# A change to a kernel

A Trainium2 kernel in raw Bass. Each change is traced through the code before it is run; then its result is given, and at the end why.

## The inputs

From the reference program:

~~~python
D_MODEL = 2048
BATCH = 1
SEQ = 512
DEPTH = 1
MIX_W = D_MODEL
ATT_W = MIX_W // 2
HEAD_DIM = 128
N_ATT_HEADS = ATT_W // HEAD_DIM
CONV_W = MIX_W // 4
CONV_TAPS = 3
POOL_W = MIX_W - ATT_W - CONV_W
POOL_WINDOWS = (2, 4, 8, 16)
POOL_GROUP = POOL_W // len(POOL_WINDOWS)
Q_BLOCK = 128
LN_EPS = 1e-5
DEEPNORM_ALPHA = (2 * DEPTH) ** 0.25
DEEPNORM_BETA = (8 * DEPTH) ** -0.25
IN_WIDTHS = (ATT_W, ATT_W, ATT_W, ATT_W, N_ATT_HEADS,
             CONV_W, CONV_W, CONV_W, CONV_W, POOL_W, POOL_W)
IN_W = sum(IN_WIDTHS)
IN_SPLITS = tuple(sum(IN_WIDTHS[:i + 1]) for i in range(len(IN_WIDTHS) - 1))
CHUNK = 64
D_MIX = D_MODEL
ATTN_WIDTH = D_MIX // 2
SSD_WIDTH = D_MIX - ATTN_WIDTH
ATTN_HEAD_DIM = 128
ATTN_Q_HEADS = ATTN_WIDTH // ATTN_HEAD_DIM
ATTN_KV_HEADS = 2
ROPE_THETA = 500000.0
ROPE_PARTIAL_DIV = 4
IDX_HEADS = 16
IDX_HEAD_DIM = 64
IDX_TOPK_MAX = 256
SSD_HEAD_DIM = 64
SSD_HEADS = SSD_WIDTH // SSD_HEAD_DIM
SSD_GROUPS = 4
SSD_STATE = 128
SSD_CONV = 4
def setup_inputs(seed=0):
    out = dict(first_inputs(seed))
    for name, value in second_inputs(seed + 1).items():
        if name != "x":
            out[name + "_2"] = value
    return out
def setup_inputs(seed=0):
    import zlib
    import numpy as np
    out = dict(_drawn_inputs(seed))
    spreads = {}
    factors = {'pool_scale': 4.027, 'conv_b_2': 8.0, 'd_skip_2': 2.692, 'ln_b_2': 5.569}
    for name, (base, spread) in spreads.items():
        noise = np.random.default_rng([zlib.crc32(name.encode()), seed]).standard_normal(out[name].shape)
        drawn = base * np.exp(spread * noise) if base else spread * noise
        out[name] = __import__('jax').numpy.asarray(drawn.astype(out[name].dtype))
    for name, factor in factors.items():
        out[name] = (out[name] * factor).astype(out[name].dtype)
    return out
~~~

## The kernel

This version passes the check below. Parts that the changes do not touch are left out, as marked.

~~~python
from contextlib import ExitStack, contextmanager
import concourse.bass as bass
from concourse import mybir
import numpy as np
P = 128
S = 512
D = 2048
QB = S // P
KT = D // P
UNIT = 1024
UK = UNIT // P
HEADS = 8
SSD_HEADS = 16
# ... lines 14 to 22 left out
T_HEAD1 = 1
T_CONV = T_HEAD1 + 4 * HEADS
T_POOL = T_CONV + 4 * 4
T_BACK1 = T_POOL + 2 * 4
T_MISC = T_BACK1 + 16
T_SSD = T_MISC + 1
# ... lines 29 to 31 left out
T_BACK2 = T_HEAD2 + 2 * HEADS
# ... lines 33 to 37 left out
BACK_TILES = 16
X_CUTS = [(0, 2), (2, 4), (4, 8), (8, 12), (12, KT)]
PC = {}
# ... lines 41 to 45 left out
class Steps:
    def __init__(self, eng, sem):
        self.eng, self.sem, self.n, self.off = eng, sem, 0, 0
    def __call__(self, ins):
        ins.then_inc(self.sem, 1)
# ... lines 51 to 53 left out
    def loop(self, start, end, per):
        n0 = self.n
        with self.eng.Fori(start, end) as i:
            self.off = (i - start) * per
            yield i
            assert self.n - n0 == per, (self.n - n0, per)
        self.off = 0
        self.n = n0 + per * (end - start)
def at(i, n=1):
# ... lines 63 to 74 stand in the diff
        def sem(name):
            return ctx.enter_context(nc.semaphore(name))
        planes_hi = sb("planes_hi", [P, KT, S], fp32r)
# ... lines 78 to 90 left out
        bias = sb("bias", [P, QB, S])
        probs = sb("probs", [P, QB, S])
        probsT = sb("probsT", [P, QB, S])
        wide = sb("wide", [P, D])
        rope_q = sb("rope_q", [P, 2, S])
        ident = sb("ident", [P, P])
        upper = sb("upper", [P, P])
        last_row = sb("last_row", [P, P])
        ones = sb("ones", [P, P])
        par = sb("par", [P, NPAR])
        cumT = sb("cumT", [SSD_HEADS, S])
        cumN = sb("cumN", [P, QB, 16])
        dtN = sb("dtN", [P, QB, 16])
        wN = sb("wN", [P, QB, 16])
        ecumN = sb("ecumN", [P, QB, 16])
        widxN = sb("widxN", [P, QB, 16])
        chunk_decay = sb("chunk_decay", [P, QB, 16])
# ... lines 108 to 112 left out
        rstd = sb("rstd", [P, QB, 2])
        top8 = sb("top8", [P, QB, 8])
# ... lines 115 to 121 stand in the diff
        gamma1 = [kT[:, 0, :], kT[:, 1, :], rope_q[:, 0, :], rope_q[:, 1, :]]
        beta1 = [vN[:, 0, :, :].rearrange("p j n -> p (j n)"), vN[:, 1, :, :].rearrange("p j n -> p (j n)"), qT, vT]
# ... lines 124 to 130 left out
        def row(r):
# ... lines 132 to 136 left out
        XBC = [probs, feats]
        Z = [[probsT[:, 0, :], probsT[:, 1, :]], [feats[:, 4, :], feats[:, 5, :]]]
        LB = [tmp[:, :], probsT[:, 2, :]]
        EB = [probsT[:, 3, :], qT[:, :]]
# ... lines 141 to 143 left out
        banks = [ctx.enter_context(nc.psum_tensor(f"bank{i}", [P, S], fp32)) for i in range(8)]
        ACC, B, O, M = banks[0:2], banks[2:6], banks[6], banks[7]
        SETS = [B, [ACC[1], ACC[0], O, M]]
        BACK_SETS = [SETS, SETS[::-1]]
        TURNED = [B, B, [O, M, B[0], B[1]], [B[2], B[3], O, M]]
        SCORES = [[B[1], B[2], B[3]], [B[0], O, M]]
        raw_loaded = [sem(f"raw_loaded{s}") for s in range(4)]
        hi_ready, lo_ready, unit_used = sem("hi_ready"), sem("lo_ready"), sem("unit_used")
# ... lines 152 to 157 left out
        consts, waits_passed = sem("consts"), sem("waits_passed")
        plane_hi, planes_ready = sem("plane_hi"), sem("planes_ready")
# ... lines 160 to 166 stand in the diff
        gate_exp, feat_done = sem("gate_exp"), sem("feat_done")
        v_turned, v_ready = sem("v_turned"), sem("v_ready")
# ... lines 169 to 173 left out
        rest_normed, rows_summed = sem("rest_normed"), sem("rows_summed")
        rows_turned, rows_stored = sem("rows_turned"), sem("rows_stored")
# ... lines 176 to 182 stand in the diff
        k_roped, q_roped = sem("k_roped"), sem("q_roped")
# ... lines 184 to 248 left out
        def _(pe):
            def mm(o, a, b, start=True, stop=True):
                return nc.tensor.matmul(o, a, b, start=start, stop=stop)
# ... lines 252 to 254 left out
            def project_first():
                pe.wait_ge(first_ready, 2)
                for e in range(KT):
# ... lines 258 to 264 left out
                    if k == UK - 1:
                        fg_last.then_inc(unit_used, 1)
# ... lines 267 to 269 left out
                last.then_inc(unit_used, 2)
            def project(tile, acc_before, planes_cut=None, between=None):
                m, p = tile
                if acc_before is not None:
                    pe.wait_ge(acc_taken, acc_before)
                for u in range(2):
                    s = 2 * p + u
                    pe.wait_ge(lo_ready, 4 * m + s - 3)
                    for k in range(UK):
                        e = u * UK + k
                        if planes_cut is not None:
                            pe.wait_ge(planes_ready, planes_cut(e))
                        hi, lo = w_hi[:, s, P * k:P * k + P], w_lo[:, s, P * k:P * k + P]
                        mm(ACC[p][:, :], hi, planes_hi[:, e, :], e == 0, False)
                        mm(ACC[p][:, :], hi, planes_lo[:, e, :], False, False)
                        last = mm(ACC[p][:, :], lo, planes_hi[:, e, :], False, e == KT - 1)
# ... lines 286 to 309 stand in the diff
                    n = P * (i + 1)
                    mm(B[i][:, 0:n], qT[:, P * i:n], kT[:, g, 0:n]).then_inc(scores_done, 1)
# ... lines 312 to 317 left out
            def head_pv(a, g, dst=O):
                pe.wait_ge(probsT_ready, a + 1)
                for j in range(QB):
                    last = mm(dst[:, P * j:S], vN[:, g, j, :], probsT[:, j, P * j:S], j == 0, j == QB - 1)
                last.then_inc(pv_done, 1)
            def turn_v(dst, src):
# ... lines 324 to 341 stand in the diff
                pe.wait_ge(cum_ready, 1)
                for i in range(QB):
                    last = turn(O[:, 8 * i:8 * i + 8], cumT[0:HEADS, P * i:P * i + P])
                last.then_inc(cum_turned, 1)
# ... lines 346 to 352 stand in the diff
                attn_start1(a)
                project(tile_at(T_HEAD1, 4 * h), first - 1)
                project(tile_at(T_HEAD1, 4 * h + 1), first)
# ... lines 356 to 362 stand in the diff
            project(tile_at(T_CONV, 1), T_CONV)
# ... lines 364 to 371 left out
            def pool_window(g):
                pe.wait_ge(pool_in, 4 - g)
                mm(O[:, :], poolw[:, g, :], tmp[:, :]).then_inc(pool_done, 1)
# ... lines 375 to 379 left out
            def back_products(blk, db, n, s, k, r):
                e, rows, o = BACK_ORDER[blk][n], slice(P * r, P * r + P), BACK_SETS[blk][db % 2][r][:, :]
# ... lines 382 to 417 left out
            def turn_rows(r):
# ... lines 419 to 424 left out
                for b in range(4):
                    if r == 1:
                        pe.wait_ge(planes_ready, 32 + b + 1)
                    if r == 2 and b >= 2:
                        pe.wait_ge(planes_ready, 32 + 4 + b - 1)
                    if r == 3:
                        pe.wait_ge(planes_ready, 32 + 4 + b + 3)
                    for k in range(4):
                        last = turn(TURNED[r][b][:, P * k:P * k + P], feats[:, 4 * r + b, P * k:P * k + P])
                    last.then_inc(rows_turned, 1)
            project_back(0, T_BACK1, {0: lambda: pool_window(0)},
# ... lines 436 to 450 stand in the diff
                        last = turn(M[:, c:c + 16], src[:, P * i:P * i + P])
                last.then_inc(prep_turned, 1)
            def spread_decay():
                pe.wait_ge(prep_ready, 1)
                mm(O[:, 0:64], last_row[:, :], ecumN[:, :, :].rearrange("p c h -> p (c h)")).then_inc(decay_spread, 1)
            def idx_scores(t):
                pe.wait_ge(idx_roped, t + 1)
                for i in range(1, QB):
# ... lines 459 to 461 left out
                    for half in range(2):
# ... lines 463 to 465 left out
                        mm(SCORES[half][i - 1][:, 0:n], QI[t][lanes, P * i:n], k_idx[lanes, 0:n]).then_inc(idx_scored, 1)
            def ssd_tile(n):
                project(tile_at(T_SSD, n), T_SSD + n - SK - 1)
# ... lines 469 to 474 stand in the diff
                last.then_inc(ssd_mm, 1)
                for src, dst in ((0, B[3]), (2, O), (3, M)):
# ... lines 477 to 482 left out
            def ssd_states(g):
                pe.wait_ge(ssd_vec, VEC_STEPS * g + 3)
                for c in range(QB - 1):
                    dst = (B[3] if c < 2 else O)[:, 256 * (c % 2):256 * (c % 2) + 256]
                    last = mm(dst, vT[:, P * c:P * c + P], states[:, c, :])
                last.then_inc(ssd_mm, 1)
            def ssd_spread(g, r):
                pe.wait_ge(ssd_vec, VEC_STEPS * g + (4, 6, 10, 13)[r])
                mm([M, O][r % 2][:, :], ones[0:SSD_HEADS, :], gT[0:SSD_HEADS, :]).then_inc(ssd_mm, 1)
            def ssd_head(g, r):
                pe.wait_ge(ssd_vec, VEC_STEPS * g + (10, 13, 15, 16)[r])
                lanes = slice(64 * (r % 2), 64 * (r % 2) + 64)
                dst, L, E = B[1 + r // 2], LB[r % 2], EB[r % 2]
# ... lines 496 to 501 left out
            def ssd_squares(g):
                pe.wait_ge(ssd_vec, VEC_STEPS * g + 17)
                mm(M[:, :], ones[:, :], LB[0], True, False)
                mm(M[:, :], ones[:, :], LB[1], False, True).then_inc(ssd_mm, 1)
            for it in range(GROUPS + 1):
# ... lines 507 to 510 left out
                    ssd_squares(g - 1)
# ... lines 512 to 529 stand in the diff
                if g >= 0:
# ... lines 531 to 546 left out
            pe.wait_ge(acc_taken, T_KV + 4 - SK)
# ... lines 548 to 569 left out
        def _(act):
            step = Steps(act, act_steps)
            def signal(ins, s, value):
                ins.then_inc(s, 1)
                act.wait_ge(s, value)
# ... lines 575 to 577 left out
            def round_unit(m, s):
                act.wait_ge(unit_used, 4 * m + s - 3)
                act.wait_ge(raw_loaded[s], 16 * m if s < 2 else 16 * (m + 1))
                signal(nc.scalar.activation(w_hi[:, s, :], raw[:, s, :], ACT.Copy), hi_ready, 4 * m + s - 3)
            def turn_round(tile, end=False):
                m, p = tile
                if not end:
                    for u in range(2):
                        round_unit(m + 1, 2 * p + u)
            def take(tile, dst, count):
                m, p = tile
                act.wait_ge(unit_used, 4 * m + 2 * p + 2)
# ... lines 590 to 592 left out
            def head_exps(a):
                for i in range(QB):
                    n = P * (i + 1)
                    act.wait_ge(logits_ready, 4 * a + i + 1)
# ... lines 597 to 604 stand in the diff
            signal(nc.scalar.activation(fg_w[:, :, 0:HEADS], fg_raw, ACT.Copy), first_hi, 1)
            for c, (k0, k1) in enumerate(X_CUTS):
# ... lines 607 to 617 left out
            act.wait_ge(unit_used, 2)
            signal(nc.scalar.activation(xs, M[0:HEADS, :], ACT.Identity,
                                        bias=par[0:HEADS, PC["b_f"]:PC["b_f"] + 1]), acc_taken, 1)
            act.wait_ge(fg_turn, 1)
            step(nc.scalar.activation(ls, ls, ACT.Exp))
            signal(nc.scalar.activation(ls, ls, ACT.Ln, bias=1.0), fg_turn, 2)
            for j, dst in enumerate((qT[:, :], kT[:, 0, :], vT[:, :], gT[:, :])):
# ... lines 625 to 634 stand in the diff
                    if j == 3:
                        act.wait_ge(feat_done, h)
# ... lines 637 to 639 left out
            def conv_tiles(j):
                for k, dst in enumerate((qT[:, :], kT[:, 0, :], vT[:, :], gT[:, :])):
                    t = tile_at(T_CONV, k, j, 4)
                    turn_round(t)
                    if k == 0:
                        act.wait_ge(feat_done, HEADS + j)
                    take(t, dst, T_CONV + 4 * j + k + 1)
                exp_gate(HEADS + j + 1)
            for k, dst in enumerate((qT[:, :], kT[:, 0, :], vT[:, :], gT[:, :])):
                t = tile_at(T_CONV, k)
                turn_round(t)
                if k == 3:
                    act.wait_ge(feat_done, HEADS)
                take(t, dst, T_CONV + k + 1)
            exp_gate(HEADS + 1)
            act.wait_ge(feat_done, HEADS)
# ... lines 656 to 658 left out
            for n in range(4):
                for k, dst in enumerate((gT[:, :], padded[:, 16:16 + S])):
# ... lines 661 to 666 stand in the diff
                    if k == 0:
                        exp_gate(HEADS + 4 + n + 1)
# ... lines 669 to 675 stand in the diff
                        act.wait_ge(feat_done, 16 * (blk + 1))
                    cut_hi(BACK_ORDER[blk][n], 16 + 32 * blk + n + 1)
# ... lines 678 to 687 left out
                if blk:
                    for db in range(4):
                        cols = slice(S * db, S * db + S)
                        act.dma_start(gamma1[db][:, :], ln1[0:1, cols].to_broadcast([P, S])).then_inc(ln1_loaded[db], 16)
                        act.dma_start(beta1[db][:, :], ln1[1:2, cols].to_broadcast([P, S])).then_inc(ln1_loaded[db], 16)
                    act.dma_start(gamma, ln2[0:1, :].to_broadcast([P, D])).then_inc(ln_loaded, 16)
                    act.dma_start(beta, ln2[1:2, :].to_broadcast([P, D])).then_inc(ln_loaded, 16)
# ... lines 695 to 716 left out
                            .then_inc(rows_stored, 16)
# ... lines 718 to 733 stand in the diff
                def store_z(r):
                    act.wait_ge(rest_scaled, r + 1)
                    act.dma_start(h_rows[P * r:P * r + P, :], row(r)).then_inc(rows_stored, 16)
# ... lines 737 to 753 left out
                else:
                    for r in range(QB):
                        root(r)
                        scale_rows(r, norm_part(r, 0))
# ... lines 758 to 770 stand in the diff
            signal(nc.scalar.activation(R[1], R[1], ACT.Ln, bias=1.0), prep_turn, 2)
# ... lines 772 to 774 left out
            def ssd_tile(it, k):
# ... lines 776 to 780 left out
                if it == GROUPS:
                    if k == 0:
                        act.wait_ge(feat_done, 16 + 2 * (it - 1))
# ... lines 784 to 832 left out
            act.wait_ge(feat_done, 16 + 2 * GROUPS)
# ... lines 834 to 851 left out
            t = tile_at(T_HEAD2, 1)
# ... lines 853 to 870 stand in the diff
            step = Steps(dve, dve_steps)
            def signal(ins, s, value):
                ins.then_inc(s, 1)
                dve.wait_ge(s, value)
            def stt(o, a, scalar, b, op0, op1):
                return V.scalar_tensor_tensor(out=o, in0=a, scalar=scalar, in1=b, op0=op0, op1=op1)
            def waited():
                dve.sem_inc(waits_passed, 1)
            def col(name, i=0):
                return par[:, at(PC[name] + i)]
# ... lines 881 to 883 left out
            def cut_lo(k, value):
                dve.wait_ge(plane_hi, value)
                signal(V.tensor_sub(planes_lo[:, k, :], feats[:, k, :], planes_hi[:, k, :].bitcast(fp32)),
                       planes_ready, value)
# ... lines 888 to 901 stand in the diff
                    dve.wait_ge(scores_done, 4 * a + i + 1)
                    step(stt(probs[:, i, 0:n], B[i][:, 0:n], -SCALE, bias[:, i, 0:n], MULT, ADD))
# ... lines 904 to 908 left out
            def head_scale(a):
                for i in range(QB):
                    n = P * (i + 1)
                    dve.wait_ge(probs_ready, 4 * a + i + 1)
                    step(V.reciprocal(rinv[:, i:i + 1], rowsum[:, i:i + 1]))
                    signal(V.tensor_scalar(probs[:, i, 0:n], probs[:, i, 0:n], rinv[:, i:i + 1], None, MULT),
                           probs_scaled, 4 * a + i + 1)
            def head_take_turned(a):
                dve.wait_ge(probs_turned, a + 1)
                for j in range(QB):
                    ins = V.tensor_copy(probsT[:, j, P * j:S], B[j][:, P * j:S])
# ... lines 920 to 923 left out
            def head_finish(a, tile, count, src=O):
                dve.wait_ge(pv_done, a + 1)
                signal(V.tensor_mul(feats[:, at(tile), :].rearrange("p a n -> p (a n)"), src[:, :], gate[:, :]),
                       feat_done, count)
# ... lines 928 to 946 left out
            dve.wait_ge(unit_used, 2)
# ... lines 948 to 954 left out
            step(stt(xs, xs, 0.0, ls, MIN, SUB))
# ... lines 956 to 962 stand in the diff
                logit_bias(a)
                head_softmax(a)
                head_gate(a + 1)
# ... lines 966 to 972 stand in the diff
            head_softmax(a)
# ... lines 974 to 993 left out
            for n, g in enumerate((3, 2, 1, 0)):
# ... lines 995 to 1001 stand in the diff
                    dst = bufs[lev % 2]
                    sh = 1 << lev
                    step(V.tensor_add(dst[:, 16:16 + S], src[:, 16:16 + S], src[:, 16 - sh:16 - sh + S]))
                    src = dst
# ... lines 1006 to 1017 stand in the diff
                               MULT, ADD), rows_taken, 16 * blk + 4 * db + r + 1)
# ... lines 1019 to 1033 left out
                def row_done(r):
                    if r < QB - 1:
                        dve.wait_ge(rows_summed, (QB - 1) * blk + r + 1)
                    else:
                        dve.wait_ge(unit_used, 2 * (first + 16))
                    take_rows(3, r)
                    signal(V.bn_aggr(mv[:, r, :], stats[:, r, :, :]), var_ready, 4 * blk + r + 1)
                def scale_rest(r):
# ... lines 1042 to 1053 stand in the diff
                        dve.wait_ge(plane_hi, n)
                        signal(V.tensor_sub(planes_lo[:, 4 * b:4 * b + 4, P * r:P * r + P],
# ... lines 1056 to 1058 left out
                def finish_resid(db):
                    dve.wait_ge(resid_loaded[db % 2], 16 * (2 * blk + db // 2 + 1))
# ... lines 1061 to 1065 left out
                for db in range(3):
                    finish_resid(db)
                    dve.wait_ge(unit_used, 2 * (first + 4 * db + 4))
# ... lines 1069 to 1099 left out
            SK = BACK_TILES
            def rope(dst, src, lanes, table, mask, ins_signal, value, scratch):
# ... lines 1102 to 1105 left out
                ins = V.tensor_add(dst[0:lanes, :], dst[0:lanes, :], scratch[0:lanes, :])
                if ins_signal is None:
                    step(ins)
                else:
# ... lines 1110 to 1116 stand in the diff
            signal(stt(R[1], R[0], -1.0, R[0], MULT, MIN), prep_turn, 1)
            step(V.tensor_copy(R[3], gT[96:112, :]))
# ... lines 1119 to 1127 left out
            for c in range(QB):
                chunk, end = slice(P * c, P * c + P), P * c + P - 1
                ins = V.tensor_scalar(R[1][:, chunk], cumT[:, chunk], -1.0, cumT[:, end:end + 1], MULT, ADD)
                if c < QB - 1:
                    step(ins)
                else:
# ... lines 1134 to 1149 stand in the diff
                if it == GROUPS:
                    rope(QI[k], QI[k], P, rope_i, swap8, idx_roped, k + 1, padded[:, 16:16 + S])
                    return
                if k < 4:
                    dst = XBC[it % 2][:, k, :]
                    ch = 4 * it + k
                    step(V.tensor_scalar(dst, padded[:, 16:16 + S], col("conv_w2", 4 * ch + 3), col("conv_b2", ch), MULT, ADD))
                    for c in (2, 1, 0):
                        ins = stt(dst, padded[:, 13 + c:13 + c + S], col("conv_w2", 4 * ch + c), dst, MULT, ADD)
# ... lines 1159 to 1162 left out
                else:
                    dst = Z[it % 2][k - 4]
# ... lines 1165 to 1167 left out
            def ssd_rows(g):
# ... lines 1169 to 1171 left out
                for t, src in ((0, O), (1, M)):
                    dve.wait_ge(ssd_mm, mm0 + 3 + t)
                    for col_of, dst in ((dtN, xdt), (wN, states)):
                        for h in range(2):
                            d = dst[:, :, P * t + 64 * h:P * t + 64 * h + 64]
                            x = src[:, :].rearrange("p (c f) -> p c f", c=QB)[:, :, 64 * h:64 * h + 64]
                            ins = V.tensor_mul(d, x, col_of[:, :, at(4 * g + 2 * t + h)].to_broadcast([P, QB, 64]))
# ... lines 1179 to 1185 left out
            def segments(g, r, value):
                for c in range(QB):
                    chunk = slice(P * c, P * c + P)
                    ins = stt(LB[r % 2][:, chunk], [M, O][r % 2][:, chunk], cumN[:, c, at(4 * g + r)], upper[:, :], SUB, ADD)
# ... lines 1190 to 1193 left out
            def operands(g, r, value):
                dve.wait_ge(ssd_exp, EXP_STEPS * g + 2 * r + 2)
                L, E = LB[r % 2], EB[r % 2]
# ... lines 1197 to 1210 left out
            def ssd_gated(g):
                dve.wait_ge(ssd_mm, MM_STEPS * g + 13)
                for t in range(2):
# ... lines 1214 to 1216 left out
                    ins = V.tensor_mul(sq, z, z)
# ... lines 1218 to 1226 left out
            for it in range(GROUPS + 1):
# ... lines 1228 to 1251 left out
                if it == 1:
                    dve.wait_ge(rope_i_loaded, 16)
                    rope(k_idx, k_idx, 64, rope_i, swap8, None, 0, bias[:, 0, :])
# ... lines 1255 to 1267 stand in the diff
                    operands(g, 2, 15)
# ... lines 1269 to 1273 left out
            def sum_scores(t):
                for i in range(1, QB):
                    for half in range(2):
# ... lines 1277 to 1280 left out
                        if t == 0 and half == 0:
                            ins = V.tensor_scalar(bias[:, i, 0:w], relu, wi, None, MULT)
                        else:
                            ins = stt(bias[:, i, 0:w], relu, wi, bias[:, i, 0:w], MULT, ADD)
# ... lines 1285 to 1294 left out
            for r in range(TOPK // 8):
                for i in range(1, QB):
# ... lines 1297 to 1299 left out
                    V.max(top8[:, i, :], bias[:, i, 0:n]).then_inc(keys_found, 1)
                for i in range(1, QB):
                    n = P * (i + 1)
                    dve.wait_ge(keys_found, 3 * r + i)
                    V.match_replace(bias[:, i, 0:n], top8[:, i, :], bias[:, i, 0:n], TAKEN).then_inc(keys_taken, 1)
# ... lines 1305 to 1311 left out
            dve.wait_ge(acc_taken, T_KV - SK + 2)
            rope(kT[:, 0, :], kT[:, 0, :], P, rope_q, swap16, None, 0, padded[:, 16:16 + S])
            rope(kT[:, 1, :], kT[:, 1, :], P, rope_q, swap16, k_roped, 1, padded[:, 16:16 + S])
            def rope_head(h):
# ... lines 1316 to 1339 stand in the diff
def rope_table(rows, cols):
    rot = cols // 4
    half = rot // 2
# ... lines 1343 to 1423 left out
~~~

## The check

Each version is built for the chip and then run in the instruction-level simulator with its race detector on. The run must end, and the outputs must be finite and agree with the reference within bounds. A version can fail by a data race, a semaphore race, a deadlock, NaN or inf, wrong values, a read of memory that it has not written, or a refusal by the build. The simulator fills memory that was never written with NaN and refuses most reads of bytes that still belong to an earlier tile.

## Change 1, to the kernel above

~~~diff
--- before.py
+++ after.py
@@ -63,12 +63,14 @@
     return bass.ds(i, n)
 def tile_at(first, n, i=0, per=0):
     return (first + n) // 2 + i * (per // 2), (first + n) % 2
-BACK_ORDER = [list(range(12)) + [15, 14, 13, 12], list(range(8, 16)) + list(range(8))]
+BACK_ORDER = [list(range(12)) + [15, 14, 13, 12], list(range(4)) + list(range(8, 16)) + list(range(4, 8))]
+EARLY = 4
 def block_kernel(nc, x_t, x_rows, w_fg, stream, params, pool_w, ln1, ln2, rope_idx, rope_qk, out):
     fp32, fp32r = mybir.dt.float32, mybir.dt.float32r
     ACT, ALU, AX = mybir.ActivationFunctionType, mybir.AluOpType, mybir.AxisListType.X
     MULT, ADD, SUB, MIN, MAX = ALU.mult, ALU.add, ALU.subtract, ALU.min, ALU.max
     h_rows = nc.dram_tensor("h_rows", [S, D], fp32, kind="Internal").ap()
+    cum_dram = nc.dram_tensor("cum_dram", [HEADS, S], fp32, kind="Internal").ap()
     with ExitStack() as ctx:
         def sb(name, shape, dt=fp32):
             return ctx.enter_context(nc.sbuf_tensor(name, shape, dt))
@@ -115,7 +117,7 @@
         ea = sb("ea", [SSD_HEADS, 1])
         sqrt_table = sb("sqrt_table", [P, 1])
         causal = rope_q[:, 1, :]
-        cum_row = rope_q[0:SSD_HEADS, 0, :]
+        cum_rows = rope_q[:, 0, :]
         poolw = probsT[:, 0, :].rearrange("p (g d) -> p g d", g=4)
         gamma = probsT[:, :, :].rearrange("p a b -> p (a b)")
         beta = wide[:, :]
@@ -160,7 +162,7 @@
         act_steps, dve_steps, pool_steps = sem("act_steps"), sem("dve_steps"), sem("pool_steps")
         fg_turn = sem("fg_turn")
         cum_ready, cum_turned = sem("cum_ready"), sem("cum_turned")
-        cum_row_ready, cum_spread = sem("cum_row_ready"), sem("cum_spread")
+        cum_stored, cum_loaded = sem("cum_stored"), sem("cum_loaded")
         scores_done, logits_ready = sem("scores_done"), sem("logits_ready")
         probs_ready, probs_scaled = sem("probs_ready"), sem("probs_scaled")
         probs_turned, probsT_ready, pv_done = sem("probs_turned"), sem("probsT_ready"), sem("pv_done")
@@ -176,7 +178,7 @@
         rest_scaled, act_scaled, bank_scaled = sem("rest_scaled"), sem("act_scaled"), sem("bank_scaled")
         ln1_loaded = [sem(f"ln1_loaded{db}") for db in range(4)]
         prep_turn, prep_turned = sem("prep_turn"), sem("prep_turned")
-        prep_ready, decay_spread = sem("prep_ready"), sem("decay_spread")
+        prep_ready, decay_spread, decay_taken = sem("prep_ready"), sem("decay_spread"), sem("decay_taken")
         idx_roped, idx_scored, idx_summed = sem("idx_roped"), sem("idx_scored"), sem("idx_summed")
         relu_done = sem("relu_done")
         keys_found, keys_taken = sem("keys_found"), sem("keys_taken")
@@ -286,24 +288,24 @@
                     last.then_inc(unit_used, 1)
                     if u == 0 and between is not None:
                         between()
-            def project_half(tile, half, acc_before=None):
+            def project_part(tile, row, rows, acc_before=None):
                 m, p = tile
                 if acc_before is not None:
                     pe.wait_ge(acc_taken, acc_before)
-                tokens = slice(256 * half, 256 * half + 256)
+                tokens = slice(P * row, P * (row + rows))
                 for u in range(2):
                     s = 2 * p + u
-                    if half == 0:
+                    if row == 0:
                         pe.wait_ge(lo_ready, 4 * m + s - 3)
                     for k in range(UK):
                         e = u * UK + k
                         if e % 4 == 0:
-                            pe.wait_ge(planes_ready, 32 + 4 * (2 * half + 1) + e // 4 + 1)
+                            pe.wait_ge(planes_ready, 32 + 4 * (row + rows - 1) + e // 4 + 1)
                         hi, lo = w_hi[:, s, P * k:P * k + P], w_lo[:, s, P * k:P * k + P]
                         mm(ACC[p][:, tokens], hi, planes_hi[:, e, tokens], e == 0, False)
                         mm(ACC[p][:, tokens], hi, planes_lo[:, e, tokens], False, False)
                         last = mm(ACC[p][:, tokens], lo, planes_hi[:, e, tokens], False, e == KT - 1)
-                    if half == 1:
+                    if row + rows == QB:
                         last.then_inc(unit_used, 1)
             def head_scores(g):
                 for i in range(QB):
@@ -324,18 +326,16 @@
                 for j in range(QB):
                     last = turn(dst[:, P * j:P * j + P], src[:, P * j:P * j + P])
                 last.then_inc(v_turned, 1)
-            def turn_and_spread(h):
+            def turn_head_v(h):
                 pe.wait_ge(acc_taken, T_HEAD1 + 4 * h + 3)
                 turn_v(M, vT)
-                pe.wait_ge(cum_row_ready, h + 1)
-                if h:
-                    pe.wait_ge(feat_done, h)
-                mm(O[:, :], ones[0:HEADS, :], cum_row[0:HEADS, :]).then_inc(cum_spread, 1)
             def attn_start1(a):
                 pe.wait_ge(acc_taken, T_HEAD1 + 4 * a + 2)
                 head_scores(0)
             def attn_pv1(a):
                 pe.wait_ge(v_ready, a + 1)
+                if a:
+                    pe.wait_ge(feat_done, a)
                 head_pv(a, 0)
             pe.wait_ge(consts, 1)
             def turn_cum():
@@ -346,7 +346,7 @@
             project_first()
             project(tile_at(T_HEAD1, 1), None)
             project(tile_at(T_HEAD1, 2), 2, between=turn_cum)
-            project(tile_at(T_HEAD1, 3), 3, between=lambda: turn_and_spread(0))
+            project(tile_at(T_HEAD1, 3), 3, between=lambda: turn_head_v(0))
             for h in range(1, HEADS):
                 a = h - 1
                 first = T_HEAD1 + 4 * h
@@ -356,7 +356,7 @@
                 head_turn(a)
                 project(tile_at(T_HEAD1, 4 * h + 2), first + 1)
                 attn_pv1(a)
-                project(tile_at(T_HEAD1, 4 * h + 3), first + 2, between=lambda: turn_and_spread(h))
+                project(tile_at(T_HEAD1, 4 * h + 3), first + 2, between=lambda: turn_head_v(h))
             a = HEADS - 1
             attn_start1(a)
             project(tile_at(T_CONV, 0), T_CONV - 1)
@@ -436,15 +436,17 @@
                          {(2, 0): lambda: turn_rows(0), (3, 2): lambda: turn_rows(1)})
             SK = BACK_TILES
             pe.wait_ge(rows_taken, 14)
-            project_half(tile_at(T_MISC, 0), 0, T_MISC - SK - 1)
+            project_part(tile_at(T_MISC, 0), 0, 1, T_MISC - SK - 1)
             turn_rows(2)
-            project_half(tile_at(T_SSD, 0), 0)
+            project_part(tile_at(T_SSD, 0), 0, 1)
+            project_part(tile_at(T_MISC, 0), 1, 1)
             turn_rows(3)
-            project_half(tile_at(T_MISC, 0), 1)
-            project_half(tile_at(T_SSD, 0), 1)
+            project_part(tile_at(T_SSD, 0), 1, 1)
+            project_part(tile_at(T_MISC, 0), 2, 2)
+            project_part(tile_at(T_SSD, 0), 2, 2)
             def prepare():
                 pe.wait_ge(prep_turn, 5)
-                srcs = [cumT[:, :]] + [probs[0:SSD_HEADS, k, :] for k in range(4)]
+                srcs = [cumT[:, :]] + [bias[0:SSD_HEADS, k, :] for k in range(4)]
                 for k, src in enumerate(srcs):
                     for i in range(QB):
                         c = 64 * k + 16 * i
@@ -469,6 +471,8 @@
             def ssd_turn(g):
                 xbc = XBC[g % 2]
                 pe.wait_ge(silu_done, 6 * g + 4)
+                if g == 0:
+                    pe.wait_ge(decay_taken, 1)
                 for c in range(QB):
                     chunk = slice(P * c, P * c + P)
                     last = mm(B[0][:, chunk], xbc[:, 0, chunk], xbc[:, 1, chunk])
@@ -512,18 +516,18 @@
                 if g >= 0:
                     ssd_turn(g)
                 ssd_tile(6 * it + 1)
-                if g < 0:
-                    prepare()
-                else:
+                if g >= 0:
                     ssd_states(g)
                     ssd_spread(g, 0)
                 ssd_tile(6 * it + 2)
                 if g < 0:
-                    spread_decay()
+                    prepare()
                 else:
                     ssd_spread(g, 1)
                 ssd_tile(6 * it + 3)
-                if g >= 0:
+                if g < 0:
+                    spread_decay()
+                else:
                     ssd_head(g, 0)
                     ssd_spread(g, 2)
                 ssd_tile(6 * it + 4)
@@ -597,8 +601,15 @@
                     signal(nc.scalar.activation(probs[:, i, 0:n], probs[:, i, 0:n], ACT.Exp, bias=nmax[:, i:i + 1],
                                                 scale=-1.0, accum_out=rowsum[:, i:i + 1]),
                            probs_ready, 4 * a + i + 1)
+            def load_cum_row(a):
+                act.dma_start(cum_rows, cum_dram[a:a + 1, :].to_broadcast([P, S])).then_inc(cum_loaded, 16)
             def cut_hi(k, value):
                 signal(nc.scalar.activation(planes_hi[:, k, :], feats[:, k, :], ACT.Copy), plane_hi, value)
+            def cut_early(blk, first):
+                act.wait_ge(unit_used, 2 * first - 1)
+                act.wait_ge(feat_done, 24 * blk + EARLY)
+                for n in range(EARLY):
+                    cut_hi(BACK_ORDER[blk][n], 16 + 32 * blk + n + 1)
             act.dma_start(par[:, :], params).then_inc(par_loaded, 16)
             act.wait_ge(fg_zeroed, 1)
             act.wait_ge(fg_loaded, 16)
@@ -625,10 +636,16 @@
                 t = tile_at(T_HEAD1, j)
                 turn_round(t)
                 take(t, dst, T_HEAD1 + j + 1)
-            act.wait_ge(cum_ready, 1)
+                if j == 1:
+                    act.wait_ge(cum_ready, 1)
+                    act.dma_start(cum_dram, cumT[0:HEADS, :]).then_inc(cum_stored, 16)
+                if j == 2:
+                    act.wait_ge(cum_stored, 16)
+                    load_cum_row(0)
             exp_gate(1)
-            with step.loop(1, HEADS, 0) as h:
+            for h in range(1, HEADS):
                 head_exps(h - 1)
+                load_cum_row(h)
                 for j, dst in enumerate((qT[:, :], kT[:, 0, :], vT[:, :], gT[:, :])):
                     t = tile_at(T_HEAD1, j, h, 4)
                     turn_round(t)
@@ -661,6 +678,8 @@
                     t = tile_at(T_POOL, 2 * n + k)
                     if 2 * n + k < 7:
                         turn_round(t)
+                    else:
+                        cut_early(0, T_BACK1)
                     if k == 0:
                         act.wait_ge(feat_done, HEADS + 4 + n)
                     take(t, dst, T_POOL + 2 * n + k + 1)
@@ -669,7 +688,7 @@
             def back_and_norm(blk, first, rows_in, after_cut):
                 act.wait_ge(unit_used, 2 * first)
                 act.wait_ge(feat_done, 16 * blk + 15)
-                for n in range(KT):
+                for n in range(EARLY, KT):
                     if n == KT - 1:
                         turn_round(tile_at(first, 0))
                         turn_round(tile_at(first, 1))
@@ -718,16 +737,16 @@
                 def cut_turned(r):
                     for b in range(4):
                         n, bank = 4 * r + b + 1, TURNED[r][b]
-                        if b < 2:
+                        if b < 3:
                             act.wait_ge(rows_turned, n)
                             for k in range(4):
                                 cols, e = bank[:, P * k:P * k + P], 4 * b + k
                                 ins = nc.scalar.activation(cols, cols, ACT.Identity,
                                                            bias=par[:, PC["ln1_b"] + e:PC["ln1_b"] + e + 1],
                                                            scale=par[:, PC["ln1_g"] + e:PC["ln1_g"] + e + 1])
-                            signal(ins, act_scaled, 2 * r + b + 1)
+                            signal(ins, act_scaled, 3 * r + b + 1)
                         else:
-                            act.wait_ge(bank_scaled, 2 * r + b - 1)
+                            act.wait_ge(bank_scaled, r + 1)
                         signal(nc.scalar.activation(
                             planes_hi[:, 4 * b:4 * b + 4, P * r:P * r + P],
                             bank[:, :].rearrange("p (k n) -> p k n", k=4), ACT.Copy), plane_hi, 32 + n)
@@ -758,13 +777,13 @@
                         if r:
                             store_rows(r - 1)
                     store_rows(QB - 1)
-            back_and_norm(0, T_BACK1, x_rows, {1: lambda: turn_round(tile_at(T_POOL, 7))})
+            back_and_norm(0, T_BACK1, x_rows, {EARLY: lambda: turn_round(tile_at(T_POOL, 7))})
             SK = BACK_TILES
             act.wait_ge(planes_ready, 48)
             act.dma_start(rope_q[:, :, :], rope_qk).then_inc(rope_q_loaded, 16)
             turn_round(tile_at(T_MISC, 0))
             take(tile_at(T_MISC, 0), gT[:, :], T_MISC - SK + 1)
-            R = [probs[0:SSD_HEADS, k, :] for k in range(4)]
+            R = [bias[0:SSD_HEADS, k, :] for k in range(4)]
             act.wait_ge(prep_turn, 1)
             step(nc.scalar.activation(ea[:, :], par[0:SSD_HEADS, PC["a_log"]:PC["a_log"] + 1], ACT.Exp))
             step(nc.scalar.activation(R[1], R[1], ACT.Exp))
@@ -853,18 +872,26 @@
             turn_round(t)
             take(t, gT[:, :], T_HEAD2 - SK + 2)
             exp_gate(17)
-            with step.loop(1, HEADS, 0) as h:
+            def head_tiles2(h):
                 head_exps(HEADS + h - 1)
                 t = tile_at(T_HEAD2, 0, h, 2)
                 turn_round(t)
                 act.wait_ge(q_roped, h)
                 take(t, tmp[:, :], T_HEAD2 - SK + 2 * h + 1)
                 t = tile_at(T_HEAD2, 1, h, 2)
-                turn_round(t)
+                if isinstance(h, int):
+                    round_unit(t[0] + 1, 2 * t[1])
+                    cut_early(1, T_BACK2)
+                    round_unit(t[0] + 1, 2 * t[1] + 1)
+                else:
+                    turn_round(t)
                 act.wait_ge(feat_done, 16 + 2 * GROUPS + h)
                 take(t, gT[:, :], T_HEAD2 - SK + 2 * h + 2)
                 exp_gate(17 + h)
-            back_and_norm(1, T_BACK2, h_rows, {3: lambda: head_exps(2 * HEADS - 1)})
+            with step.loop(1, HEADS - 1, 0) as h:
+                head_tiles2(h)
+            head_tiles2(HEADS - 1)
+            back_and_norm(1, T_BACK2, h_rows, {EARLY + 1: lambda: head_exps(2 * HEADS - 1)})
         @block.vector
         def _(dve):
             V = nc.vector
@@ -888,14 +915,11 @@
             def cut_back(blk, start, end):
                 for n in range(start, end):
                     cut_lo(BACK_ORDER[blk][n], 16 + 32 * blk + n + 1)
-            def pick_cum_row(a):
-                signal(V.tensor_scalar(cum_row[0:HEADS, :], cumT[0:HEADS, :], ident[0:HEADS, at(a)], None, MULT),
-                       cum_row_ready, a + 1)
             def logit_bias(a):
-                dve.wait_ge(cum_spread, a + 1)
+                dve.wait_ge(cum_loaded, 16 * (a + 1))
                 for i in range(QB):
                     n = P * (i + 1)
-                    step(stt(bias[:, i, 0:n], O[:, 0:n], cumN[:, i, at(a)], causal[:, S - n:S], SUB, ADD))
+                    step(stt(bias[:, i, 0:n], cum_rows[:, 0:n], cumN[:, i, at(a)], causal[:, S - n:S], SUB, ADD))
             def head_softmax(a):
                 for i in range(QB):
                     n = P * (i + 1)
@@ -956,7 +980,6 @@
             signal(V.tensor_tensor_scan(cumT[0:HEADS, :], probs[0:HEADS, 0, :], xs, 0.0, MULT, ADD), cum_ready, 1)
             dve.wait_ge(cum_turned, 1)
             step(V.tensor_copy(cumN[:, :, 0:HEADS], O[:, 0:32].rearrange("p (i h) -> p i h", i=QB)))
-            pick_cum_row(0)
             take_v(0, 1)
             with step.loop(1, HEADS, 18) as h:
                 a = h - 1
@@ -966,7 +989,6 @@
                 head_scale(a)
                 head_take_turned(a)
                 head_finish(a, a, a + 1)
-                pick_cum_row(h)
                 take_v(0, h + 1)
             a = HEADS - 1
             logit_bias(a)
@@ -995,7 +1017,7 @@
                 w = 2 << g
                 head_gate(HEADS + 4 + n + 1)
                 if g == 0:
-                    cut_back(0, 0, 2)
+                    cut_back(0, 0, EARLY)
                 dve.wait_ge(acc_taken, T_POOL + 2 * n + 2)
                 src = padded
                 for lev in range(g + 1):
@@ -1006,12 +1028,10 @@
                 step(stt(tmp[:, :], src[:, 16:16 + S], 1.0 / w, padded[:, 16:16 + S], MULT, SUB))
                 step(V.tensor_mul(tmp[:, 0:w - 1], src[:, 16:16 + w - 1], par[:, PC["inv_count"]:PC["inv_count"] + w - 1]))
                 signal(V.tensor_sub(tmp[:, 0:w - 1], tmp[:, 0:w - 1], padded[:, 16:16 + w - 1]), pool_in, n + 1)
-                if g == 0:
-                    cut_back(0, 2, 4)
                 dve.wait_ge(pool_done, n + 1)
                 signal(stt(feats[:, 12 + g, :], O[:, :], col("pool_scale", g), gate[:, :], MULT, MULT),
                        feat_done, 12 + n + 1)
-            cut_back(0, 4, KT)
+            cut_back(0, EARLY, KT)
             def back_and_norm(blk, first):
                 def take_rows(db, r):
                     signal(stt(feats[:, 4 * r + db, :], resid[db % 2][:, r, :], ALPHA, BACK_SETS[blk][db % 2][r][:, :],
@@ -1042,12 +1062,11 @@
                     part = half_row(r, 1)
                     signal(V.tensor_scalar(part, part, rstd[:, r, 0:1], rstd[:, r, 1:2], MULT, ADD), rest_scaled, r + 1)
                 def scale_turned(r):
-                    for b in (2, 3):
-                        dve.wait_ge(rows_turned, 4 * r + b + 1)
-                        for k in range(4):
-                            cols, e = TURNED[r][b][:, P * k:P * k + P], 4 * b + k
-                            ins = V.tensor_scalar(cols, cols, col("ln1_g", e), col("ln1_b", e), MULT, ADD)
-                        signal(ins, bank_scaled, 2 * r + b - 1)
+                    dve.wait_ge(rows_turned, 4 * r + 4)
+                    for k in range(4):
+                        cols, e = TURNED[r][3][:, P * k:P * k + P], 12 + k
+                        ins = V.tensor_scalar(cols, cols, col("ln1_g", e), col("ln1_b", e), MULT, ADD)
+                    signal(ins, bank_scaled, r + 1)
                 def cut_turned(r):
                     for b in range(4):
                         n = 32 + 4 * r + b + 1
@@ -1110,7 +1129,7 @@
                     signal(ins, ins_signal, value)
             swap8 = [i + 8 if i < 8 else i - 8 if i < 16 else i for i in range(32)]
             swap16 = [(i + 16) % 32 for i in range(32)]
-            R = [probs[0:SSD_HEADS, k, :] for k in range(4)]
+            R = [bias[0:SSD_HEADS, k, :] for k in range(4)]
             dve.wait_ge(acc_taken, T_MISC - SK + 1)
             step(V.tensor_copy(R[0], gT[64:80, :]))
             step(V.tensor_scalar(R[0], R[0], par[0:SSD_HEADS, PC["dt_bias"]:PC["dt_bias"] + 1], None, ADD))
@@ -1134,16 +1153,17 @@
                     signal(ins, prep_turn, 3)
             dve.wait_ge(prep_turn, 4)
             signal(V.tensor_mul(R[1], R[1], R[0]), prep_turn, 5)
-            dve.wait_ge(prep_turned, 1)
-            for k, dst in enumerate((cumN, dtN, wN, ecumN, widxN)):
-                ins = V.tensor_copy(dst[:, :, :], M[:, 64 * k:64 * k + 64].rearrange("p (c h) -> p c h", c=QB))
-                if k < 4:
-                    step(ins)
-                else:
-                    signal(ins, prep_ready, 1)
+            def take_prepared():
+                dve.wait_ge(prep_turned, 1)
+                for k, dst in enumerate((cumN, dtN, wN, ecumN, widxN)):
+                    ins = V.tensor_copy(dst[:, :, :], M[:, 64 * k:64 * k + 64].rearrange("p (c h) -> p c h", c=QB))
+                    if k < 4:
+                        step(ins)
+                    else:
+                        signal(ins, prep_ready, 1)
             def take_decay():
                 dve.wait_ge(decay_spread, 1)
-                step(V.tensor_copy(chunk_decay[:, :, :], O[:, 0:64].rearrange("p (c h) -> p c h", c=QB)))
+                signal(V.tensor_copy(chunk_decay[:, :, :], O[:, 0:64].rearrange("p (c h) -> p c h", c=QB)), decay_taken, 1)
             def silu_tile(n):
                 it, k = divmod(n, 6)
                 dve.wait_ge(acc_taken, T_SSD - SK + n + 1)
@@ -1255,13 +1275,15 @@
                     step(V.tensor_copy(k_idx[64:128, :], k_idx[0:64, :]))
                 silu_tile(6 * it + 2)
                 if it == 0:
-                    take_decay()
+                    take_prepared()
                 if it >= 1:
                     dve.wait_ge(ssd_mm, MM_STEPS * g + 9)
                     pick_row(g, 3, 11)
                     segments(g, 2, 12)
                     operands(g, 1, 13)
                 silu_tile(6 * it + 3)
+                if it == 0:
+                    take_decay()
                 if it >= 1:
                     dve.wait_ge(ssd_mm, MM_STEPS * g + 11)
                     segments(g, 3, 14)
@@ -1316,24 +1338,29 @@
                 dve.wait_ge(acc_taken, T_HEAD2 - SK + 2 * h + 1)
                 rope(qT, tmp, P, rope_q, swap16, q_roped, h + 1, padded[:, 16:16 + S])
             rope_head(0)
-            with step.loop(1, HEADS, 17) as h:
+            def head2(h):
                 a = HEADS + h - 1
                 head_softmax(a)
                 head_gate(16 + h)
                 head_scale(a)
                 head_take_turned(a)
                 rope_head(h)
-                head_finish(a, h - 1, 24 + h)
+            with step.loop(1, HEADS - 1, 17) as h:
+                head2(h)
+                head_finish(HEADS + h - 1, h - 1, 24 + h)
+            head2(HEADS - 1)
+            cut_back(1, 0, EARLY)
+            head_finish(2 * HEADS - 2, HEADS - 2, 23 + HEADS)
             a = 2 * HEADS - 1
-            cut_back(1, 0, 2)
+            cut_back(1, EARLY, 5)
             head_softmax(a)
-            cut_back(1, 2, 4)
+            cut_back(1, 5, 6)
+            head_scale(a)
+            cut_back(1, 6, 7)
             head_gate(24)
-            cut_back(1, 4, 5)
-            head_scale(a)
-            cut_back(1, 5, 7)
+            cut_back(1, 7, 8)
             head_take_turned(a)
-            cut_back(1, 7, 9)
+            cut_back(1, 8, 9)
             head_finish(a, HEADS - 1, 32, B[0])
             cut_back(1, 9, KT)
             back_and_norm(1, T_BACK2)
~~~

### Trace

1. Hunks in order.
   - `BACK_ORDER[1]` becomes 0-3, 8-15, 4-7; `EARLY = 4`; DRAM `cum_dram` [8, 512] is added.
   - `cum_row` (16 partitions) becomes `cum_rows = rope_q[:, 0, :]`; `cum_stored`/`cum_loaded` replace two semaphores; `decay_taken` is added.
   - `project_half` becomes `project_part` over 128-token rows; `turn_and_spread` loses the spread into O; `attn_pv1` gains a `feat_done` wait.
   - PE order around `turn_rows(2)`/`(3)` changes; R moves from `probs` to `bias`; `prepare` and `spread_decay` move one tile later; `ssd_turn(0)` waits `decay_taken`.
   - ACT gains `load_cum_row` and `cut_early`; its first head loop is unrolled and its second peels the last trip.
   - The scaling of turned banks becomes three on ACT, one on DVE.
   - DVE: `logit_bias` reads `cum_rows`; cuts are regrouped; `take_prepared` and `take_decay` move; the head loop is peeled.

2. `cum_dram`: who writes before the read? ACT at j = 1 waits `cum_ready` 1, which follows the scan into `cumT`, then stores with +16. At j = 2 it waits `cum_stored` 16 before `load_cum_row(0)`. The Trainium skill's DMA page says only the full increment means the data has landed, and that is the wait used. The scan needs `fg_turn` 2, which ACT issued before this loop, so the earlier wait forms no cycle. Rows 0..7 are written and a = 0..7 are read.

3. Can load h overwrite `cum_rows` while DVE reads it? `load_cum_row(h)` follows `head_exps(h - 1)`, which waits `logits_ready` up to 4h. DVE issues those after `logit_bias(h - 1)`, whose `step`s precede the softmax. At h = 1 the waits reach 4; at h = 4, 16; at h = 7, 28. DVE waits `cum_loaded` 16(a+1) = 16, 80, 128 for a = 0, 4, 7. Only one such load is in flight, since the next is issued after DVE passed the last wait, so no partial counts mix. `causal` is the other half of `rope_q`, and the later `rope_qk` load waits `planes_ready` 48.

4. Did removing the spread take away a guard on O, M or B? O: `attn_pv1(0)` waits `v_ready` 1, signalled by `take_v(0, 1)` after the `step` that copies O into `cumN`; for a ≥ 1 it waits `feat_done` a, meaning `head_finish(a - 1)` has read O. M: `turn_head_v(h)` comes after `attn_pv1(h - 1)`, which waited `v_ready` h, so the last turn in M was taken. B: `head_pv` waits `probsT_ready` before the next scores. All three stay ordered.

5. The DVE loop still asserts 18 steps; `pick_cum_row` used `signal`, not `step`, so the count holds. `head2` plus `head_finish` keeps 17 over h = 1..6, with h = 7 peeled. The ACT loops have 0 steps.

6. `cut_early(0, T_BACK1)`: does it overwrite planes still being multiplied? T_BACK1 = 57; the wait is `unit_used` 113. `take` of tile t waits 2t + 2, so tile 56 is finished at 114, and 113 means its u = 0 half (e = 0..7) is done. Planes 0..3 are free; u = 1 reads 8..15. `feat_done` 4 covers feats 0..3. `plane_hi` counts 17..20, as before. DVE cuts the low planes after `plane_hi`, so it inherits that order.

7. Could this stall? At n = 3 DVE waits for these cuts before taking POOL 7. ACT needs POOL 7's first unit; its weights were rounded at POOL 5, and the wait for `feat_done` 15 at k = 0 means window n = 2 is over. ACT cuts, then takes tile 7. `{EARLY: ...}` rounds tile 58 after cut 4, with no wait on it by then.

8. Block 1, h = 7. `round_unit(t[0] + 1, 2 * t[1])` waits 4m + 2p + 1, the same as 2·first − 1. `cut_early(1, ...)` waits `feat_done` 28, and trips h = 1..4 produced feats 0..3 with 25..28. `plane_hi` runs 49..52 after 48. DVE runs `head2(7)`, whose `rope_head(7)` needs ACT's earlier q take, then the cuts, then `head_finish` to 31. ACT's gate take waits 31, after its own cuts. No cycle appears.

9. Block 1 tail: ACT waits 31, cuts n = 4 and 5, then `head_exps(15)`. DVE cuts 4, does the softmax, cuts 5, scales, cuts 6, gates, cuts 7, takes turned, cuts 8, finishes. ACT needs logits only after cut 5, and DVE provides them after cut 4. At each head stage at least as many planes are ready as before (5 against 2 at softmax, 8 against 7 at take, 9 against 9 at finish), so PE hooks at their old places are reached. Feat 7 is last in the order. The weight packing order for the new `BACK_ORDER` is in left-out lines.

10. `project_part`: MISC is tile 73 (ACC[1]), SSD tile 74 (ACC[0]); DVE freed both at `rows_taken` 14 (db 3, r = 1). Each row range finishes all 16 e before the next range of that bank starts. The skill's PSUM page says `first_mm` clears bits over the bank, not data, so finished columns survive. Waits: row 0 up to 36, row 1 up to 40, rows 2-3 up to 48. `lo_ready` is at row 0, `unit_used` at the last part only, in MISC then SSD order.

11. `turn_rows(2)` now runs after 36 rather than 40. Its own waits 37 and 38 guard B[0], B[1]; `turn_rows(3)` waits 39..42, one per bank. Does PE starve DVE? It needs fewer planes first, so every old enabling condition is met earlier.

12. Scaling: ACT does b = 0..2 with `act_scaled` 3r + b + 1 (1, 2, 3; ...; 12); DVE does b = 3 after `rows_turned` 4r + 4, signals `bank_scaled` r + 1, and ACT waits exactly that. The operands are fp32 PSUM, legal for both.

13. R in `bias`: the reason is visible, as `silu_tile(0)` writes `XBC[0] = probs` before the later `prepare`. Both ACT and DVE definitions and `srcs` moved. The next printed `bias` write, the `k_idx` scratch at it = 1, follows `take_prepared`'s `prep_turned` wait, so PE's reads are over. Aliases of `bias` in left-out lines cannot be checked.

14. At it = 0: PE runs tile 2, `prepare` (prep_turn 5), tile 3, `spread_decay` (prep_ready); DVE runs silu 2, take, silu 3, `take_decay`. No mutual wait. M is released through `prep_ready`, O through `decay_taken` before `ssd_turn(0)`.

15. Weighing: the riskiest new access is `cut_early` writing planes while PE still multiplies; `act.wait_ge(unit_used, 2 * first - 1)` closes it. Residual doubt lies in unseen aliases of `bias` and the host packing. The forecast is a pass.

Verdict before the run: it passes the check (chance of passing: 82 in 100).

### Result

The version passed the check. It also gave the right result on a Trainium2 chip.

## Why change 1 passed

A near version failed with a data race:

~~~text
PsumBankConflict: PSUM bank conflict (core 0): PE WRITE(bank6) and the earlier DVE READ(bank6) both use PSUM bank 6, partitions 0-31, and nothing orders them: the earlier instruction is DVE instruction #482 and engine PE is only synchronized with DVE instructions through #481.
Prior Instruction I-10786 : DVE TensorCopy wait:S[decay_spread]>=1 out=[dt.float32@chunk_decay_set:[[64, 128], [1, 64]]] in=[dt.float32@bank6_set:[[512, 128], [1, 64]]]  update:S[dve_steps]++1
[cut]
~~~

From that version to this one:

~~~diff
--- before.py
+++ after.py
@@ -179,5 +179,5 @@
         ln1_loaded = [sem(f"ln1_loaded{db}") for db in range(4)]
         prep_turn, prep_turned = sem("prep_turn"), sem("prep_turned")
-        prep_ready, decay_spread = sem("prep_ready"), sem("decay_spread")
+        prep_ready, decay_spread, decay_taken = sem("prep_ready"), sem("decay_spread"), sem("decay_taken")
         idx_roped, idx_scored, idx_summed = sem("idx_roped"), sem("idx_scored"), sem("idx_summed")
         relu_done = sem("relu_done")
@@ -472,4 +472,6 @@
                 xbc = XBC[g % 2]
                 pe.wait_ge(silu_done, 6 * g + 4)
+                if g == 0:
+                    pe.wait_ge(decay_taken, 1)
                 for c in range(QB):
                     chunk = slice(P * c, P * c + P)
@@ -1162,5 +1164,5 @@
             def take_decay():
                 dve.wait_ge(decay_spread, 1)
-                step(V.tensor_copy(chunk_decay[:, :, :], O[:, 0:64].rearrange("p (c h) -> p c h", c=QB)))
+                signal(V.tensor_copy(chunk_decay[:, :, :], O[:, 0:64].rearrange("p (c h) -> p c h", c=QB)), decay_taken, 1)
             def silu_tile(n):
                 it, k = divmod(n, 6)
~~~

The easiest place to break was bank O around `take_decay`. The change moves it from after `silu_tile(6 * it + 2)` to after `silu_tile(6 * it + 3)`. `ssd_turn(0)` waits `silu_done` for `6 * g + 4` = 4, a count the fourth silu tile (n = 3) reaches. At the old place the copy out of `O[:, 0:64]` stood before that tile on DVE, so the same wait likely covered it (the lines that raise `silu_done` are left out). At the new place the count can be reached while the copy is still to come, and `ssd_turn` then turns into O through `(2, O)`.

The near version shows this. Its message names DVE #482, a TensorCopy waiting `S[decay_spread]>=1` from bank6 to `chunk_decay`, while PE is synchronized only through #481. `O, M = banks[6], banks[7]`, so bank6 is O. The PE write is given only by bank; it is likely the turn in `ssd_turn(0)`.

The lines that differ are the repair: the copy signals `decay_taken`, and `if g == 0: pe.wait_ge(decay_taken, 1)` precedes every product of `ssd_turn(0)`. The rule, two engines on one bank and the same partitions need an order, is in the message; the Trainium skill's PSUM page states it per bank × quadrant.

The trace in hindsight. Step 14 decided it: "O through `decay_taken` before `ssd_turn(0)`" is the ordering that the near version lacked, though the step did not say that `silu_done` 4 no longer covers the moved copy. Step 15 put the greatest risk on `cut_early` instead; its wait, 2·57 − 1 = 113, recounts correctly, and so does the rest of step 6. The weight packing order in step 9's last sentence and step 13's possible aliases of `bias` rested on left-out lines, as did the position of the `EARLY + 1` hook in step 9. The result settles these for this version: it passed the check and, separately, gave the right result on the chip. The near version on a chip: not run.

To carry over. When a copy out of a PSUM bank moves past the step whose semaphore count used to imply it, check the next write to that bank for a wait that the copy itself satisfies.
